# A change to a kernel

A Trainium2 kernel in Tile. Each change is traced through the code before it is run; then its result is given, and at the end why.

## The inputs

From the reference program:

~~~python
D_MODEL = 1024
BATCH = 1
SEQ = 1024
DEPTH = 2
GRID_W = 64
CTX_LEN = 256
HEAD_DIM = 64
N_GROUPS = 4
GROUP_W = D_MODEL // N_GROUPS
HEADS_A = GROUP_W // HEAD_DIM
KV_A = HEADS_A // 2
HEADS_B = GROUP_W // HEAD_DIM
KV_B = HEADS_B // 2
D_HYENA = GROUP_W
D_FNET = GROUP_W
FNET_GROUP_DIM = 64
FNET_GROUPS = D_FNET // FNET_GROUP_DIM
WINDOW = 128
BLOCK = 128
ROPE_THETA = 10000.0
HYENA_BANDS = 8
HYENA_EMB = 2 * HYENA_BANDS + 1
HYENA_HIDDEN = 64
HYENA_FAST_DECAY = 0.3
HYENA_SLOW_DECAY = 1.5
HYENA_TARGET = 1e-2
D_FF = ((8 * D_MODEL // 3 + 63) // 64) * 64
PROJ_SIZES = (HEADS_A * HEAD_DIM, KV_A * HEAD_DIM, KV_A * HEAD_DIM,
              HEADS_B * HEAD_DIM, KV_B * HEAD_DIM, KV_B * HEAD_DIM,
              3 * D_HYENA, D_FNET)
D_PROJ = sum(PROJ_SIZES)
DEEPNORM_ALPHA = (2 * DEPTH) ** 0.25
DEEPNORM_BETA = (8 * DEPTH) ** -0.25
LN_EPS = 1e-6
NEG_INF = -1e30
kernel_name = "hybrid_dit_parallel_groups"
~~~

The reference program's inputs, by name, type and shape:

~~~text
x: float32 [1, 1024, 1024]
c: float32 [1, 1024]
ctx: float32 [1, 256, 1024]
c_ctx: float32 [1024]
w_ada: float32 [2, 1024, 6144]
b_ada: float32 [2, 6144]
w_in: float32 [2, 1024, 2048]
sink_a: float32 [2, 4]
q_norm_g: float32 [2, 64]
k_norm_g: float32 [2, 64]
hy_conv_w: float32 [2, 3, 768]
hy_conv_b: float32 [2, 768]
hy_f_w1: float32 [2, 17, 64]
hy_f_b1: float32 [2, 64]
hy_f_freq: float32 [2, 64]
hy_f_w2: float32 [2, 64, 64]
hy_f_b2: float32 [2, 64]
hy_f_w3: float32 [2, 64, 512]
hy_skip: float32 [2, 256]
fnet_w: float32 [2, 256, 256]
fnet_b: float32 [2, 256]
out_norm_g: float32 [2, 1024]
w_out: float32 [2, 1024, 1024]
b_out: float32 [2, 1024]
ln1_g: float32 [2, 1024]
ln1_b: float32 [2, 1024]
ffn_w_up: float32 [2, 1024, 5504]
ffn_b_up: float32 [2, 5504]
ffn_conv_w: float32 [2, 3, 5504]
ffn_conv_b: float32 [2, 5504]
ffn_w_down: float32 [2, 2752, 1024]
ffn_b_down: float32 [2, 1024]
ln2_g: float32 [2, 1024]
ln2_b: float32 [2, 1024]
~~~

## The kernel

This version passes the check below. Parts that the changes do not touch are left out, as marked.

~~~python
import math
from contextlib import ExitStack
import numpy as np
import concourse.bass as bass
import concourse.bass_isa as bass_isa
import concourse.tile as tile
from concourse import mybir
from concourse._compat import with_exitstack
FT = mybir.dt.float32
FR = mybir.dt.float32r
F16 = mybir.dt.float16
BF = mybir.dt.bfloat16
I32 = mybir.dt.int32
AF = mybir.ActivationFunctionType
OP = mybir.AluOpType
AX = mybir.AxisListType
PSUM = bass.MemoryType.PSUM
# ... lines 18 to 24 left out
DFF = 2752
# ... lines 26 to 28 left out
GRP = 3
LAG = 1
TICKS = (3, 3, 1, 1)
RING = 8
DEPTH = 6
FS = (0, 8, 4, 2, 6, 1, 7, 3, 5)
NS = (0, 4, 2, 6, 1, 5, 3, 7)
FM = (2, 2)
# ... lines 37 to 42 stand in the diff
W0 = 7
E4 = "dve"
def bcast(ap, n=128):
    return bass.AP(tensor=ap.tensor, offset=ap.offset, ap=[[0, n]] + [list(d) for d in ap.ap])
class Kernel:
    def __init__(self, ctx, tc, a, dbg=None, upto=None):
        self.ctx, self.tc, self.nc, self.a = ctx, tc, tc.nc, a
        self.dbg = dbg or {}
        self.upto = upto
    def pool(self, name, es=None, bufs=1, space=None, side=None):
        kw = {} if space is None else {"space": space}
        if side:
            kw["side"] = side
        if space is not DRAM:
            kw["reuse_waits"] = "tile"
        return (es or self.ctx).enter_context(self.tc.tile_pool(name=name, bufs=bufs, **kw))
# ... lines 59 to 61 left out
    def pow2(self, bound, pool, name, least=2.0 ** -60, top=15):
        nc = self.nc
        n = bound.shape[1]
# ... lines 65 to 73 left out
    def most(self, mx, sp, name):
        nc = self.nc
        m = sp.tile([128, 2], FT, name=name + "mo")
        if mx.shape[1] > 1:
# ... lines 78 to 81 left out
    def root(self, sums, sp, name):
        nc = self.nc
        m = sp.tile([128, 3], FT, name=name + "rt")
        if sums.shape[1] > 1:
# ... lines 86 to 91 left out
    def split(self, hi, lo, src, scale, lo_eng="dve"):
        nc = self.nc
        if lo_eng == "pool":
            nc.vector.tensor_scalar(src, src, scale, None, op0=OP.mult)
            nc.scalar.activation(hi, src, AF.Copy)
            nc.gpsimd.tensor_tensor(lo, src, hi, op=OP.subtract)
            return
        nc.scalar.activation(hi, src, AF.Copy, scale=scale)
        nc.vector.scalar_tensor_tensor(lo, src, scale, hi, op0=OP.mult, op1=OP.subtract)
    def consts(self):
# ... lines 102 to 111 left out
        self.magic = p.tile([128, 1], FT, name="magic")
        nc.vector.memset(self.magic, 12582912.0)
        self.dram = self.pool("dram", space=DRAM)
        self.seqs = {0: [("x", 16, 0, 0), ("c", 4, 1024, 16)], 1: [("x", 16, 0, 0)]}
        self.KF = {(l, s): self.dram.tile([128, na // 2 + 1, 512], FT, name=f"KF{s}{l}")
                   for l in range(2) for s, na, _, _ in self.seqs[l]}
        self.xd = [self.dram.tile([L + LC, D], FT, name=f"xd{i}") for i in range(2)]
        self.wr = self.pool("wr", bufs=4)
        self.wp = self.pool("wp", bufs=4)
        self.sides = ("left", "right")
# ... lines 122 to 133 left out
    def raw(self, shape):
        t = self.wr.tile([128, 1024], FT, name="wraw")
        return t if shape is None else t.rearrange("p (a b) -> p a b", b=shape)
    def silu_c(self):
# ... lines 138 to 143 left out
        for r in range(2):
            nc.scalar.activation(self.cs[:, :, r], cr[:, r], AF.Silu)
        self.mod = [p.tile([128, 2, 48], FT, name=f"mod{l}") for l in range(2)]
        self.modd = [self.dram.tile([2, 6 * D], FT, name=f"modd{l}") for l in range(2)]
    def adaln(self, l, groups, sp, pp, tag):
        nc, a = self.nc, self.a
        for g in groups:
            bt = sp.tile([128, 512], FT, name="adb", bufs=1)
            nc.gpsimd.memset(bt, 0.0)
            src = a["b_ada"][l, g * 2048:(g + 1) * 2048].rearrange("(j n) -> j n", j=4)
            for j in range(4):
                for r in range(2):
                    nc.sync.dma_start(bt[32 * j + r:32 * j + r + 1, :], src[j:j + 1, :])
            ps = pp.tile([128, 512], FT, name=tag)
            for kt in range(8):
                for i in range(2):
                    w = self.raw(None)
# ... lines 161 to 166 left out
                yield
            row = self.row = sp.tile([128, 512], FT, name="adr", bufs=1)
            nc.vector.tensor_add(row, ps, bt)
            yield
# ... lines 171 to 173 left out
            pt = pp.tile([128, 4, 128], FT, name=tag)
            for i in range(4):
                nc.tensor.transpose(pt[:, i, :], row[:, i * 128:(i + 1) * 128], self.identf)
            for r in range(2):
                dst = self.mod[l][:, r, g * 16:(g + 1) * 16].rearrange("p (j i) -> p i j", j=4)
                nc.vector.tensor_copy(dst, pt.rearrange("p i (j q) -> p i j q", j=4)[:, :, :, r])
            yield
# ... lines 181 to 193 left out
    def normed(self, xn, xt, sp, eng="dve"):
# ... lines 195 to 197 left out
        if eng == "dve":
            nc.vector.tensor_scalar(xn, xt, mu, r, op0=OP.subtract, op1=OP.mult)
        else:
            nc.scalar.activation(xn, xt, AF.Identity, scale=r, bias=mv[:, 4:5])
    def normed_sums(self, xn, xt, sums, sp, tp):
        nc = self.nc
        mv = sp.tile([128, 5], FT, name="mvs")
        if sums.shape[1] == 2:
# ... lines 206 to 209 left out
        nc.scalar.activation(junk, xt, AF.Square, bias=mv[:, 0:1], accum_out=mv[:, 1:2])
# ... lines 211 to 213 left out
        nc.scalar.activation(xn, xt, AF.Identity, scale=mv[:, 3:4], bias=mv[:, 4:5])
# ... lines 215 to 222 left out
    def h_vectors(self, l, half, first=None):
# ... lines 224 to 228 left out
        if first:
            nc.vector.tensor_scalar(v[:, 0], sc, 1.0, first[0], op0=OP.add, op1=OP.mult)
            self.v = nc.vector.tensor_scalar(v[:, 1], sh, first[0], None, op0=OP.mult).ins
            return (v,) + first[1:]
# ... lines 233 to 239 left out
        S, inv = self.pow2(bb[:, 2:3], sp, "hvp" + i)
# ... lines 241 to 244 left out
    def turned(self, xns, kt, pp, tag, bufs):
        ps = pp.tile([128, 512], FT, name=tag, bufs=bufs)
# ... lines 247 to 249 left out
    def make_h(self, xns, hh, hl, t0, v, r, tp, pp, tag="hps", bufs=2, dve=False, xT=None):
        nc = self.nc
        n = len(xns) * 128
        for kt in range(8):
            ps = self.turned(xns, kt, pp, tag, bufs) if xT is None else xT[:, kt]
            s, b = v[:, 0, r, kt:kt + 1], v[:, 1, r, kt:kt + 1]
            hi = hh[:, kt, t0:t0 + n]
            nc.scalar.activation(hi, ps[:, :n], AF.Identity, scale=s, bias=b)
# ... lines 258 to 260 left out
            else:
                nc.scalar.activation(tmp[:, :n], ps[:, :n], AF.Identity, scale=s, bias=b)
            e = nc.vector if dve and kt % 2 else nc.gpsimd
            e.tensor_tensor(hl[:, kt, t0:t0 + n], tmp[:, :n], hi, op=OP.subtract)
    def begin(self, l):
        self.p1 = ExitStack()
        side = self.sides[0]
# ... lines 268 to 271 left out
    def start(self):
        nc = self.nc
        self.begin(0)
        self.bgp = self.pool("bgp", self.p2, bufs=3, space=PSUM, side=self.sides[1])
        with ExitStack() as es:
# ... lines 277 to 280 left out
            def norm(t, eng):
                xt = tp.tile([128, D], FT, name="xt", bufs=3)
                nc.sync.dma_start(xt, self.src(0, t))
# ... lines 284 to 289 left out
            for kt in range(8):
                nc.scalar.activation(xT[:, kt], self.turned(xns[:4], kt, self.mp, "hps", 2), AF.Copy)
            for i, _ in enumerate(self.adaln(0, (0,), tp, self.bgp, "bg")):
                if i == W0:
                    self.load_in(0, ORDER[0])
                elif i == 8:
                    first = self.h_first()
            self.hv = self.h_vectors(0, 0, first)
# ... lines 298 to 305 left out
    def load_w(self, src, width, p, sp, name, kts=8, act=False):
# ... lines 307 to 309 left out
        else:
            per = 2048 // width
            t = [self.wp.tile([128, 2048], F16, name="w16").rearrange("p (a b) -> p a b", b=width)
                 for _ in range(2 * kts // per)]
            hi, lo = t if len(t) == 2 else (t[0][:, :kts], t[0][:, kts:])
        n = max(1, kts * width // 1024)
        per = kts // n
        mx = sp.tile([128, n], FT, name=name + "mx")
        raws = []
        for i in range(n):
            raw = self.raw(width)
            self.lw = nc.sync.dma_start(raw, src[:, i * per:(i + 1) * per])
            if act:
                self.sumsq(mx[:, i:i + 1], raw, hi[:, i * per:(i + 1) * per])
            else:
                nc.vector.tensor_reduce(mx[:, i:i + 1], raw, axis=AX.XY, op=OP.max, apply_absolute_value=True)
            raws.append(raw)
        m2 = self.root(mx, sp, name) if act else self.most(mx, sp, name)
        S, inv = self.pow2(m2, sp, name + "p")
        for i in range(n):
            s = slice(i * per, (i + 1) * per)
# ... lines 331 to 335 left out
    def run(self, out):
        for l in range(2):
            self.l = l
            self.p2 = ExitStack()
            if l == 0:
                self.start()
            else:
                self.bgp = self.pool("bgp", self.p2, bufs=3, space=PSUM, side=self.sides[1])
# ... lines 344 to 350 left out
    def project(self, l):
        nc, a = self.nc, self.a
        A, B = self.sides
        nt = NT if l == 0 else NX
        self.gain_vectors(l)
        d = self.dram
# ... lines 357 to 365 left out
        with ExitStack() as eu:
            u = self.pool("bgu", eu, side=B).tile([128, nt, 256], FT, name="u")
# ... lines 368 to 371 left out
            self.bg = [self.filter_spectrum(l)]
            ef = es.enter_context(ExitStack())
            cp = self.pool("fmc", ef, side=A)
            tp = self.pool("fmt", ef, bufs=2, side=A)
            pp = self.mp
# ... lines 377 to 459 left out
    def tick(self, n=1):
        while n > 0 and self.bg:
            try:
                next(self.bg[0])
                n -= 1
            except StopIteration:
                self.bg.pop(0)
    def mm3(self, ps, ah, al, bh, bl, ks=range(8)):
# ... lines 468 to 472 left out
    def qkv_chunk(self, l, ch, hh, hl, whi, wlo, sc, zb, tp):
        nc, a = self.nc, self.a
        g, kv = ch // 2, ch % 2
        p, dst, pp = self.cp, self.qkv[g], self.mp
# ... lines 477 to 489 left out
        S, self.asc[ch] = self.pow2(b, p, "s" + i, least=1.0, top=10)
# ... lines 491 to 493 left out
        for t0 in range(0, nq, 4):
# ... lines 495 to 503 left out
            for t in range(t0, t0 + m, 2):
# ... lines 505 to 524 left out
                if t < NX:
                    src = tp.tile([128, 2, 256], FT, name="rope", bufs=1)[:, :, :w]
# ... lines 527 to 537 left out
                else:
                    src = z[:, :, 0:w]
# ... lines 540 to 579 left out
    def attend(self, l):
        nc = self.nc
        A, B = self.sides
        with ExitStack() as es:
            tp = self.pool("atm", es, bufs=2, side=A)
            pt = self.pool("atp", es, space=PSUM, side=A)
            po = self.pool("ato", es, space=PSUM, side=B)
            nt = NT if l == 0 else NX
            self.woe = ExitStack()
            wop = self.pool("wo", self.woe, side=B)
# ... lines 590 to 593 left out
            ap = self.pool("ata", es, side=B)
            ada = [self.adaln(y, (g,), ap, po, "ada") for y, g in ((0, 1), (0, 2), (1, 0), (1, 1), (1, 2))]
            wo = [self.load_wo(l, i, wop) for i in range(2)]
            self.bg = [ada[0], wo[0], ada[1], wo[1]] + ada[2:] if l == 0 else wo
            self.att_main(l, tp, pt, po)
    def att_main(self, l, tp, pt, pq):
# ... lines 600 to 605 left out
        def unit(ch, kv):
            s, d = {}, self.qkv[ch]
            for n, shape in (("qT", [128, 2, nq * 128]), ("kT", [128, NT * 128]), ("k2", [128, NT * 128]),
                             ("qlT", [128, 2, nq * 128]), ("ql", [128, 2, nq, 66]), ("vh", [128, NT, 65]),
                             ("vl", [128, NT, 64])):
                s[n] = tp.tile(shape, F16, name=n)
            hs = slice(2 * kv, 2 * kv + 2)
# ... lines 613 to 620 left out
            s["es"] = tp.tile([128, nq, 2], FT, name="es")
            return s
        def top(ch, h):
# ... lines 624 to 630 left out
            yield
            for t in range(nq):
# ... lines 633 to 639 left out
                for i, (k0, k1) in enumerate(parts):
# ... lines 641 to 650 left out
                    yield
# ... lines 652 to 655 left out
            nc.vector.tensor_scalar(m[:, 1], m[:, 0], al[:, 2:3], None, op0=OP.subtract)
# ... lines 657 to 659 left out
            if ch == 0:
# ... lines 661 to 663 left out
                nc.scalar.activation(s["es"][:, :, j], m[:, 0], AF.Exp, scale=al[:, 0:1])
            yield
            for t0, n in tgroups:
# ... lines 667 to 669 left out
                nc.scalar.activation(qlT[0:66, j, t0 * 128:(t0 + n) * 128], ps[:66, :n].rearrange("p a b -> p (a b)"),
                                     AF.Copy)
# ... lines 672 to 678 left out
        def scores(ch, h, b0, i, k, q0, q1):
# ... lines 680 to 683 left out
            c = slice((q0 - b0) * 128, (q1 - b0) * 128)
            masks = [(b, m) for b, m in ((k - 1, 1), (k + 1, 0)) if q0 <= b < q1] if ch == 0 and k < NX else []
            kb = slice(k * 128, (k + 1) * 128)
            qs = slice(q0 * 128, q1 * 128)
# ... lines 688 to 695 left out
            nc.scalar.activation(p32, ps[:, c], AF.Exp, scale=self.al[ch][:, 0:1])
            if i % 3 == 1:
                nc.scalar.activation(ph[:, c], p32, AF.Copy)
            else:
                nc.vector.tensor_copy(ph[:, c], p32)
            (nc.vector if i % 3 == 2 else nc.gpsimd).tensor_tensor(pl[:, c], p32, ph[:, c], op=OP.subtract)
# ... lines 702 to 712 left out
        def done(po, ch, h, b0, nb):
# ... lines 714 to 716 left out
                nc.vector.tensor_add(d, po[:, :nb, 64], s["es"][:, b0:b0 + nb, h % 2])
# ... lines 718 to 725 left out
            if h == 3:
                to = [self.oT[x][:, 2 * ch:2 * ch + 2, b0 * 128:(b0 + nb) * 128].rearrange("p i (c d) -> p i c d", c=nb)
                      for x in range(2)]
                self.bg.insert(0, self.finish(l, ch, og[ch], b0, nb, tp, pq, "po", to))
                self.tick()
                if (b0, nb) == blocks[-1]:
                    self.dump(f"og{ch}_{l}", og[ch])
        jobs = [(ch, h) for ch in (1, 0) for h in range(4)]
        for _ in top(*jobs[0]):
# ... lines 735 to 745 left out
        for n, (ch, h) in enumerate(jobs):
            ahead = top(*jobs[n + 1]) if n + 1 < len(jobs) else iter(())
            todo = [(b0, nb, keys_of(ch, b0)) for b0, nb in blocks]
            total = sum(len(k) for _, _, k in todo)
            at, steps, most = 0, 0, nq + 2 + NX * (jobs[min(n + 1, 7)][0] + 1)
            for b0, nb, keys in todo:
                blk = [None, ch, h, b0, nb, keys]
                for i, (k, q0, q1) in enumerate(keys):
# ... lines 754 to 759 left out
                    self.tick(TICKS[3])
        drain(0)
        self.tick(1000)
# ... lines 763 to 771 left out
        S, self.oinv = self.pow2(b[:, 1:2], p, f"gnp{l}")
        nc.vector.tensor_scalar(gn, gn, S, None, op0=OP.mult)
        self.gn = gn
    def finish(self, l, g, o, t0, n, tp, pp, tag, to=None):
        nc = self.nc
        ms = tp.tile([128, 2, 4], FT, name="gms", bufs=2)[:, :, :n]
        if True:
            for t in range(n):
                sq = tp.tile([128, 256], FT, name="gsq", bufs=1)
                nc.scalar.activation(sq, o[:, t0 + t], AF.Square, scale=1.0 / 16, accum_out=ms[:, 0, t:t + 1])
# ... lines 782 to 797 left out
        for t in range(n):
            if True:
                nc.scalar.activation(o[:, t0 + t], o[:, t0 + t], AF.Copy, scale=ms[:, 1, t:t + 1])
            else:
                nc.vector.tensor_scalar(o[:, t0 + t], o[:, t0 + t], ms[:, 1, t:t + 1], None, op0=OP.mult)
        yield
        for i in range(2):
            ps = pp.tile([128, 4, 128], FT, name=tag, bufs=3 if tag == "bg" else 2)
# ... lines 806 to 808 left out
            nc.scalar.activation(to[0][:, i], ps[:, :n], AF.Copy, scale=gs)
            nc.vector.scalar_tensor_tensor(to[1][:, i], ps[:, :n], gs, to[0][:, i], op0=OP.mult, op1=OP.subtract)
# ... lines 811 to 813 left out
    def row_bcast(self, pool, src, name):
        t = pool.tile([128, D], FT, name=name)
        self.nc.sync.dma_start(t, bcast(src))
# ... lines 817 to 820 left out
    def load_wo(self, l, i, p):
# ... lines 822 to 826 left out
        yield
    def out_proj(self, l):
        nc, a = self.nc, self.a
        A, B = self.sides
        nt = NT if l == 0 else NX
        self.h2e = ExitStack()
        h2 = self.pool("h2p", self.h2e, side=A)
        with ExitStack() as es:
            self.H2 = [h2.tile([128, 8, nt * 128], F16, name=n) for n in ("h2h", "h2l")]
            cp = self.pool("oc", es, side=A)
            sp = self.pool("os", es, bufs=4, side=A)
            tp = self.pool("ot", es, bufs=2, side=A)
            xp = self.pool("ox", es, bufs=5, side=A)
            op = self.pool("opp", es, bufs=2, space=PSUM, side=A)
            pp = self.pool("oph", es, bufs=2, space=PSUM, side=B)
            lg, lb = self.row_bcast(cp, a["ln1_g"][l], "rlg"), self.row_bcast(cp, a["ln1_b"][l], "rlb")
            v, self.h2inv, _ = self.h_vectors(l, 1)
# ... lines 844 to 846 left out
            def rows_of(r):
                if r not in rows:
                    g, gb = self.row_bcast(cp, self.modd[l][r, 2 * D:3 * D], "rgate"), cp.tile([128, D], FT, name="rgb")
                    bt = self.raw(None)
# ... lines 851 to 857 left out
            def first(t):
                gate, gb = rows_of(int(t >= NX))
                xt = self.raw(None)
                nc.sync.dma_start(xt, self.src(l, t))
                nc.vector.scalar_tensor_tensor(xt, xt, ALPHA, gb, op0=OP.mult, op1=OP.add)
                ps = op.tile([128, 1024], FT, name="ops")
                c = slice(t * 128, (t + 1) * 128)
# ... lines 865 to 877 left out
            def third(t0, n):
                self.make_h([xns[t] for t in range(t0, t0 + n)], *self.H2, t0 * 128, v, int(t0 >= NX), tp, pp, dve=t0 == 4)
            self.staged([8, 9] * (nt > NX) + list(range(NX)), first, second, third)
        self.woe.close()
    def src(self, l, t):
# ... lines 883 to 886 left out
    def ffn(self, l, out):
        nc, a = self.nc, self.a
        A, B = self.sides
        nt = NT if l == 0 else NX
        nn = nt * 128
        hh, hl = self.H2
        groups = [[21]] + [list(range(i, i + GRP)) for i in range(0, 21, GRP)]
        with ExitStack() as es:
            fp = self.pool("fa", es, side=B)
            acc = fp.tile([128, nt, D], FT, name="acc")
            cv = fp.tile([128, 43, 5], FT, name="cv")
            cb = fp.tile([128, 43], FT, name="cb")
            ed = fp.tile([128, 43, 2], FT, name="ed")
            bt = self.row_bcast(fp, a["ffn_b_down"][l], "bt")
            sp = self.pool("fs", es, bufs=4, side=B)
            gp = self.pool("fg", es, bufs=1, side=B)
# ... lines 903 to 909 stand in the diff
            nc.vector.tensor_add(cb, cv[:, :, 0], cv[:, :, 1])
            nc.vector.tensor_add(cb, cb, cv[:, :, 2])
            nc.vector.tensor_mul(cb, cb, cv[:, :, 4])
# ... lines 913 to 919 stand in the diff
                nc.vector.tensor_scalar(ws[:, 0:3], cv[:, col, 0:3], ws[:, 3:4], None, op0=OP.mult)
                parts = [(pp.tile([128, 1024], FT, name="ux"), 0, L)]
                if nt > NX:
                    parts.append((pp.tile([128, 512], FT, name="uc"), L, LC))
                runs = [(ps[:, o:o + min(512, n)], t0 + o, min(512, n)) for ps, t0, n in parts for o in range(0, n, 512)]
                for rs in ([[r] for r in runs[2:] + runs[:2]] if early else [runs]):
                    for kt in range(8):
                        for w, h, first, last in ((whi, hh, kt == 0, False), (whi, hl, False, False),
# ... lines 928 to 934 stand in the diff
                    nc.vector.scalar_tensor_tensor(d[:, 1:], ps[:, :n - 1], ws[:, 0:1], d[:, 1:],
                                                   op0=OP.mult, op1=OP.add)
                    nc.vector.scalar_tensor_tensor(d[:, :n - 1], ps[:, 1:n], ws[:, 2:3], d[:, :n - 1],
                                                   op0=OP.mult, op1=OP.add)
                    e = d[:, 0:n:n - 1]
                    nc.gpsimd.tensor_tensor(e, e, ed[:, col], op=OP.add)
                return u
            def down(t, ps, half, grp, g, w):
                gh, gl = g[int(t >= nh)]
                c = slice(t % nh * 128, t % nh * 128 + 128)
                hc = slice(half * 512, (half + 1) * 512)
# ... lines 946 to 952 left out
                        nc.tensor.matmul(ps, gh[:64, i, c], w[1][:64, i, hc], start=False, stop=e)
            def add(part, gi, grp, g, w, sc):
                for t in range(part * nh, part * nh + nh):
                    for half in range(2):
                        hc = slice(half * 512, (half + 1) * 512)
                        ps = dp.tile([128, 512], FT, name="dps")
                        down(t, ps, half, grp, g, w)
                        nc.vector.scalar_tensor_tensor(acc[:, t, hc], ps, sc, bt[:, hc] if gi == 0 else acc[:, t, hc],
# ... lines 961 to 987 stand in the diff
                self.allmax(m1[:, 1:2], m1[:, 0:1])
                S, ginv = self.pow2(m1[:, 1:2], sp, "gsp")
                nc.vector.tensor_mul(m1[:, 2:3], ginv, w[2])
                if before:
                    add(1, *before)
                g = []
                for part in range(2):
                    gh = gp.tile([128, GRP, nh * 128], F16, name=f"gh{part}")
                    gl = gp.tile([128, GRP, nh * 128], F16, name=f"gl{part}")
                    g.append((gh, gl))
                    for i, j in enumerate(grp):
                        src = gts[i][:, part * nh * 128:(part + 1) * nh * 128]
                        if j < 21:
                            self.split(gh[:, i], gl[:, i], src, S)
                        else:
                            self.split(gh[:64, i], gh[64:, i], src[:64], S[:64])
                if gi == len(groups) - 1:
# ... lines 1005 to 1010 stand in the diff
                self.begin(1)
                self.hv = self.h_vectors(1, 0)
            rp = self.pool("rc", es, side=B)
            tp = self.pool("rt", es, bufs=2, side=B)
            gate = self.gates(l, 5, rp)
            lg, lb = bt, self.row_bcast(rp, a["ln2_b"][l], "rlb")
            nc.sync.dma_start(lg, bcast(a["ln2_g"][l]))
            sums2 = {}
            def first(t):
                r = int(t >= NX)
                x2, sums = acc[:, t], sp.tile([128, 2], FT, name="rsum")
                xt = self.raw(None)
                nc.sync.dma_start(xt, self.xd[0][t * 128:(t + 1) * 128])
                for half in range(2):
                    hc = slice(half * 512, (half + 1) * 512)
                    ps = dp.tile([128, 512], FT, name="dps")
# ... lines 1027 to 1033 left out
            def second(t):
# ... lines 1035 to 1040 left out
                c = slice(t * 128, (t + 1) * 128)
                nc.sync.dma_start(self.xd[1][c] if l == 0 else out[0, c], x2)
                self.dump(f"x2_{l}_{t}", x2)
# ... lines 1044 to 1052 left out
            self.staged([8, 9] * (nt > NX) + list(range(NX)), first, second, third)
    def staged(self, order, first, second, third):
        late = None
        n = len(order)
        for i in range(n + LAG):
            if i < n:
                first(order[i])
# ... lines 1060 to 1069 left out
    def load_wd(self, l, grp, hl_pool, sp):
# ... lines 1071 to 1076 left out
        for i, j in enumerate(grp):
            k = 128 if j < 21 else 64
            raw = self.raw(None)
            for o in range(0, 128, k):
                nc.sync.dma_start(raw[o:o + k], a["w_down"][l, j * 128:j * 128 + k])
            nc.vector.tensor_reduce(mx[:, i:i + 1], raw, axis=AX.X, op=OP.max, apply_absolute_value=True)
            raws.append(raw)
        S, inv = self.pow2(self.most(mx[:, :n], sp, "wd"), sp, "wdp")
        for i, raw in enumerate(raws):
            self.split(hi[:, i], lo[:, i], raw, S)
# ... lines 1087 to 1097 stand in the diff
        w3 = wp.tile([128, 512], FT, name="w3")
        vec = wp.tile([128, 6], FT, name="vec")
        for s in range(2):
            h = slice(64 * s, 64 * s + 64)
            nc.sync.dma_start(w2[h], a["hy_f_w2"][l])
            nc.sync.dma_start(w3[h], a["hy_f_w3"][l])
            nc.sync.dma_start(vec[h, 0:3], a["k_hyvec"][l])
# ... lines 1105 to 1118 stand in the diff
                    nc.sync.dma_start(KN[s][:, i:i + 4], a["k_hydec"][:, d0 + i:d0 + i + 4])
        hids = {s: wp.tile([128, na * 64], FT, name="hid" + s) for s, na, _, _ in self.seqs[l]}
        todo = []
        for s, na, c0, _ in self.seqs[l]:
            for c in range(0, na * 64, 512):
                n = min(512, na * 64 - c)
                z = tp.tile([17, 2, 512], FT, name="z")
                nc.sync.dma_start(z[:, :, :n], a["k_hyz"][:, :, c0 + c:c0 + c + n])
                todo.append((z, hids[s][:, c:c + n], n))
# ... lines 1128 to 1145 stand in the diff
            nc.gpsimd.memset(hz, 0.0)
            nc.vector.tensor_copy(hz[:, 0:1], hid[0:64, 0:1])
            for i in range(na):
                half, j = divmod(i, na // 2)
                h = slice(64 * half, 64 * half + 64)
                ps = pp.tile([128, 512], FT, name="bg")[:, :256]
                nc.tensor.matmul(ps, hid[h, j * 128:(j + 1) * 128], w3[h, half * 256:(half + 1) * 256],
                                 start=True, stop=(i > 0))
                if i == 0:
                    nc.tensor.matmul(ps, hz, w3[0:64, 256:512], start=False, stop=True)
                nc.vector.tensor_mul(KN[s][:, i], ps, KN[s][:, i])
                if i % 2:
                    yield
            nc.vector.tensor_add(KN[s][0:1, 0], KN[s][0:1, 0], sk)
    def filter_spectrum(self, l):
        nc, a = self.nc, self.a
        add, sub = OP.add, OP.subtract
        B = self.sides[1]
        with ExitStack() as es:
# ... lines 1165 to 1180 stand in the diff
                    m = M(i)
                    ps = pp.tile([128, 512], FT, name="bg")
                    self.fwd(V, real, m, tp, ps)
                    kf = tp.tile([128, 512], FT, name="kf", bufs=2)
                    nc.scalar.activation(kf, ps, AF.Copy, scale=(1.0 if real else 2.0) / (128 * na))
                    nc.sync.dma_start(self.KF[l, s][:, c], kf)
                    yield
    def matrices(self, pool, name, src, n, g, bufs):
        m = [None]
        def get(i):
            if i % g == 0:
                k = min(g, n - i)
                m[0] = pool.tile([128, g, 2, 2, 128], FR, name=name, bufs=bufs)
                self.nc.gpsimd.dma_start(m[0][:, :k], src[:, i:i + k])
            return m[0][:, i % g, 0], m[0][:, i % g, 1]
        return get
    def dft16(self, e, o, tp, eng=None):
        nc = self.nc
        r, c1, c3 = math.sqrt(0.5), math.cos(math.pi / 8), math.cos(3 * math.pi / 8)
        add, sub, mul = OP.add, OP.subtract, OP.mult
        tt, st = self.tt, nc.vector.scalar_tensor_tensor
# ... lines 1202 to 1211 left out
        yield 0, V
        V = new()
        tt(V[:, 0], w[:, 0], w[:, 1], sub, eng)
        yield 8, V
# ... lines 1216 to 1218 left out
        yield 4, V
# ... lines 1220 to 1225 left out
        yield 2, V
# ... lines 1227 to 1229 left out
        yield 6, V
# ... lines 1231 to 1245 left out
        for i, (u, v) in enumerate(((1, 7), (3, 5))):
# ... lines 1247 to 1249 left out
            yield u, V
# ... lines 1251 to 1253 left out
            yield v, V
    def rot(self, F, x, y, c1, c3, tp, flip=False):
        nc = self.nc
        t = tp.tile([128, 2, 256], FT, name="rt")
        nc.scalar.activation(t[:, 0], y, AF.Copy, scale=c3)
        nc.vector.scalar_tensor_tensor(F[:, 0], x, c1, t[:, 0], op0=OP.mult, op1=OP.add)
        nc.scalar.activation(t[:, 1], x if flip else y, AF.Copy, scale=c3 if flip else c1)
        if flip:
            nc.vector.scalar_tensor_tensor(F[:, 1], y, c1, t[:, 1], op0=OP.mult, op1=OP.subtract)
        else:
            nc.vector.scalar_tensor_tensor(F[:, 1], x, c3, t[:, 1], op0=OP.mult, op1=OP.subtract)
    def dft4(self, e, o, tp, eng=None):
        for c, op in ((0, OP.add), (2, OP.subtract)):
            V = tp.tile([128, 2, 256], FT, name="V", bufs=2)
            self.tt(V[:, 0], e[:, 0], e[:, 1], op, eng)
            yield c, V
# ... lines 1270 to 1272 left out
        yield 1, V
    def fwd(self, v, real, M, sp, ps, bufs=2):
# ... lines 1275 to 1278 left out
        if real:
            nc.scalar.activation(hi[:, 1], v[:, 0], AF.Copy)
# ... lines 1281 to 1287 left out
        nc.scalar.activation(hi[:, 1:3], v, AF.Copy)
        nc.scalar.activation(hi[:, 0], v[:, 1], AF.Copy, scale=-1.0)
        nc.vector.tensor_sub(lo[:, 1:3], v, hi[:, 1:3].bitcast(FT))
        nc.scalar.activation(lo[:, 0], lo[:, 2].bitcast(FT), AF.Copy, scale=-1.0)
        n = 0
        for i, r in ((0, slice(1, 3)), (1, slice(0, 2))):
# ... lines 1294 to 1306 left out
    def hyena(self, l, oc):
        nc, a = self.nc, self.a
        add, sub, mul = OP.add, OP.subtract, OP.mult
        tt = self.tt
        pp = self.bgp
        with ExitStack() as es:
            tp = self.pool("hyt", es, side=self.sides[1])
            for s, na, _, _ in self.seqs[l]:
# ... lines 1315 to 1318 left out
                def back(i, c, real, ps):
                    T = N(i)
# ... lines 1321 to 1330 left out
                    nc.scalar.activation(hi[:, 0:2], P, AF.Copy)
                    tt(lo[:, 0:2], P, hi[:, 0:2].bitcast(FT), sub)
                    if not real:
                        nc.scalar.activation(hi[:, 2], P[:, 0], AF.Copy, scale=-1.0)
                        nc.scalar.activation(lo[:, 2], lo[:, 0].bitcast(FT), AF.Copy, scale=-1.0)
                    yield
                    qs = pp.tile([128, 2, 256], FT, name="bg")
                    self.inv(hi, lo, real, T, qs.rearrange("p a b -> p (a b)"))
                    n = 1 if real else 2
                    nc.scalar.activation(Q[:, c, :n], qs[:, :n], AF.Copy)
                    yield
# ... lines 1342 to 1344 left out
                for i, (c, V) in enumerate((self.dft16 if na == 16 else self.dft4)(u, u, tp)):
                    real = c in (0, h)
                    m = M(i)
                    ps = pp.tile([128, 2, 256], FT, name="bg")
                    self.fwd(V, real, m, tp, ps.rearrange("p a b -> p (a b)"), VB)
                    yield from late
                    late = back(i, c, real, ps)
                yield from late
# ... lines 1353 to 1361 left out
                while self.x0d is None:
                    yield
# ... lines 1364 to 1369 left out
            for t0 in range(0, NT if l == 0 else NX, 4):
                yield
                yield from self.finish(l, 2, oc, t0, min(4, (NT if l == 0 else NX) - t0), tp, pp, "bg")
    def idft16(self, y, Q, tp, eng=None):
        nc = self.nc
        r, c1, c3 = math.sqrt(0.5), math.cos(math.pi / 8), math.cos(3 * math.pi / 8)
        add, sub, mul = OP.add, OP.subtract, OP.mult
        tt, st = self.tt, nc.vector.scalar_tensor_tensor
        R, I = Q[:, :, 0], Q[:, :, 1]
# ... lines 1379 to 1395 left out
        nc.scalar.activation(x[:, 1], F[:, 0], AF.Copy, scale=r)
        nc.scalar.activation(x[:, 3], F[:, 1], AF.Copy, scale=-r)
# ... lines 1398 to 1431 left out
    def fnet(self, l):
        nc, a = self.nc, self.a
        add, sub, mul = OP.add, OP.subtract, OP.mult
        tt, st = self.tt, nc.vector.scalar_tensor_tensor
        r = math.sqrt(0.5)
        nt = NT if l == 0 else NX
        pp = self.bgp
        with ExitStack() as es:
            wp = self.pool("fnw", es, side=self.sides[1])
            tp = wp
            dc = wp.tile([128, 2, 64], FT, name="dc")
            nc.sync.dma_start(dc, a["k_dft64"])
            fw = wp.tile([128, 2, 256], FT, name="fw")
            nc.sync.dma_start(fw, a["fnet_w"][l].rearrange("(k p) n -> p k n", k=2))
            fb = wp.tile([128, 256], FT, name="fb")
            nc.sync.dma_start(fb, bcast(a["fnet_b"][l]))
            wh = wp.tile([128, 2, 512], FR, name="fwh")
            wl = wp.tile([128, 2, 512], FR, name="fwl")
            for kt in range(2):
                ps = pp.tile([128, 512], FT, name="bg")
                for g in range(2):
                    h = slice(64 * g, 64 * g + 64)
                    for i in range(2):
                        nc.tensor.matmul(ps[h, i * 256:(i + 1) * 256], dc[h, i], fw[h, kt], start=True, stop=True)
                nc.scalar.activation(wh[:, kt], ps, AF.Copy)
                nc.vector.tensor_sub(wl[:, kt], ps, wh[:, kt].bitcast(FT))
            yield
            zfh = wp.tile([128, 2, nt * 128], FR, name="f1")
            zfl = wp.tile([128, 2, nt * 128], FR, name="f2")
            nc.sync.dma_start(zfh.bitcast(FT), self.zfd[0])
            nc.sync.dma_start(zfl.bitcast(FT), self.zfd[1])
            Y = wp.tile([128, nt, 2, 256], FT, name="Y")
            for t in range(nt):
                ps = pp.tile([128, 512], FT, name="bg")
                c = slice(t * 128, (t + 1) * 128)
# ... lines 1467 to 1471 left out
                nc.scalar.activation(Y[:, t].rearrange("p a b -> p (a b)"), ps, AF.Copy)
                if t % 2:
                    yield
            od = wp.tile([128, nt, 256], FT, name="f1")
            O = wp.tile([128, 4, 2, 256], FT, name="f2")
# ... lines 1477 to 1479 left out
            def slot(V, c, t0, na):
# ... lines 1481 to 1486 left out
                nc.scalar.activation(hi, V, AF.Copy)
                tt(lo, V, hi.bitcast(FT), sub, nc.gpsimd)
                MH, ML = m
                yield
                ps = pp.tile([128, 512], FT, name="bg")[:, :256]
# ... lines 1492 to 1497 left out
            if nt > NX:
                for c, op in ((0, add), (1, sub)):
                    V = new()
                    tt(V, Y[:, 8], Y[:, 9], op)
                    yield from slot(V, c, NX, NCT)
            Z = Y[:, 0:8]
            tt(O, Z[:, 0:4], Z[:, 4:8], sub)
            tt(Z[:, 0:4], Z[:, 0:4], Z[:, 4:8], add)
            A, B, X, T = Z[:, 4:6], Z[:, 6:8], Z[:, 0:2], Z[:, 2:4]
            def quad(c0, c2, c4, c6):
                for c, op in ((c0, add), (c4, sub)):
                    V = new()
                    tt(V, A[:, 0], A[:, 1], op, nc.gpsimd)
                    yield from slot(V, c, 0, NX)
# ... lines 1512 to 1549 left out
def host_consts():
# ... lines 1551 to 1557 left out
    row, col = (t // 64).astype(f), (t % 64).astype(f)
# ... lines 1559 to 1591 left out
def host_layout(inp):
# ... lines 1593 to 1608 left out
    up = inp["ffn_w_up"].reshape(2, 8, 128, 2, DFF)
# ... lines 1610 to 1638 left out
~~~

## The check

Each version is built for the chip and then run in the instruction-level simulator with its race detector on. The run must end, and the outputs must be finite and agree with the reference within bounds. A version can fail by a data race, a semaphore race, a deadlock, NaN or inf, wrong values, a read of memory that it has not written, or a refusal by the build. The simulator fills memory that was never written with NaN and refuses most reads of bytes that still belong to an earlier tile. Tile gives a tile its slot at its first write; tiles of one tag take their slots in the order in which the code first writes them, while other ready work may be reordered; a deadlock over slots is found when the kernel is built. The race detector takes semaphore waits and drains, with what follows from them, as order. Queue order serves between TensorE's matmuls and transposes, except in the row-tile case below; on another engine it does not order a compute instruction's write after an earlier compute instruction's read, whatever the distance. It also counts as data races, when nothing orders them, two engines on one PSUM bank and 32-partition quadrant, reads included; two matmuls from different row tiles of one tiling mode into one bank and quadrant; and two Pool instructions in which different Q7 cores both read or both write the same 16 partitions, the cores being counted from each operand's start partition. A wait on an engine's compute instruction covers its earlier compute instructions. Most reads of SBUF or PSUM bytes last written under another tensor's name are refused, padding included.

## Change 1, to the kernel above

~~~diff
--- before.py
+++ after.py
@@ -37,6 +37,7 @@
 HM = (1, 2)
 SM = (2, 2)
 VB = 2
+FA = 1
 GV = (6, 7)
 LV = ()
 ORDER = (6, 5, 4, 7, 2, 3, 0, 1)
@@ -903,7 +904,7 @@
             wd = self.pool("fwd", es, bufs=2, side=B)
             dp = self.pool("fdp", es, bufs=2, space=PSUM, side=B)
             eup = es.enter_context(ExitStack())
-            tp = self.pool("ft", eup, bufs=3, side=A)
+            tp = self.pool("ft", eup, bufs=2, side=A)
             g3 = self.pool("fg3", eup, bufs=4, side=A)
             pp = self.pool("fp", eup, bufs=2, space=PSUM, side=A)
             nc.sync.dma_start(cv, a["k_ffcv"][l])
@@ -913,7 +914,7 @@
             nc.vector.tensor_add(cb, cb, cv[:, :, 3])
             for i in range(2):
                 nc.vector.scalar_tensor_tensor(ed[:, :, i], cv[:, :, 2 * i], -1.0, cv[:, :, 4], op0=OP.mult, op1=OP.mult)
-            def up(col, src, early=False):
+            def up(col, src, pool, early=False):
                 whi, wlo, winv = self.load_w(src, 128, None, sp, "up")
                 ws = sp.tile([128, 4], FT, name="ws")
                 nc.vector.tensor_mul(ws[:, 3:4], winv, self.h2inv)
@@ -928,7 +929,7 @@
                                                   (wlo, hh, False, kt == 7)):
                             for o, t0, n in rs:
                                 nc.tensor.matmul(o, w[:, kt], h[:, kt, t0:t0 + n], start=first, stop=last)
-                u = tp.tile([128, nn], FT, name="u")
+                u = pool.tile([128, nn], FT, name="u")
                 for ps, t0, n in parts:
                     d = u[:, t0:t0 + n]
                     nc.scalar.activation(d, ps[:, :n], AF.Identity, scale=ws[:, 1:2], bias=cb[:, col:col + 1])
@@ -961,27 +962,29 @@
                                                        op0=OP.mult, op1=OP.add)
             nh = nt // 2
             before = None
+            self.bg = [self.filter_ahead(1, self.pool("fha", es, side=B), dp)] if l == 0 else []
             for gi, grp in enumerate(groups):
                 gts = []
                 mx = sp.tile([128, GRP], FT, name="gmx")
                 for i, j in enumerate(grp):
-                    g32 = g3.tile([128, nn], FT, name="g32")
                     k = 128
                     if j < 21:
-                        ua = up(2 * j, a["w_up"][l, j, :, :, 0:128])
-                        ug = up(2 * j + 1, a["w_up"][l, j, :, :, 128:256])
-                        nc.scalar.activation(ua, ua, AF.Silu)
-                        nc.vector.tensor_mul(g32, ua, ug)
+                        g32 = up(2 * j, a["w_up"][l, j, :, :, 0:128], g3)
+                        ug = up(2 * j + 1, a["w_up"][l, j, :, :, 128:256], tp)
+                        nc.scalar.activation(g32, g32, AF.Silu)
+                        nc.vector.tensor_mul(g32, g32, ug)
                     else:
                         k = 64
-                        ua = up(42, a["w_upl"][l], True)
+                        g32 = up(42, a["w_upl"][l], g3, True)
                         ug = tp.tile([128, nn], FT, name="u")
-                        nc.scalar.activation(ug[0:64], ua[64:128], AF.Copy)
-                        nc.scalar.activation(ua[0:64], ua[0:64], AF.Silu)
-                        nc.vector.tensor_mul(g32[0:64], ua[0:64], ug[0:64])
+                        nc.scalar.activation(ug[0:64], g32[64:128], AF.Copy)
+                        nc.scalar.activation(g32[0:64], g32[0:64], AF.Silu)
+                        nc.vector.tensor_mul(g32[0:64], g32[0:64], ug[0:64])
                         nc.vector.memset(mx[:, i:i + 1], 0.0)
                     nc.vector.tensor_reduce(mx[:k, i:i + 1], g32[:k], axis=AX.X, op=OP.max, apply_absolute_value=True)
                     gts.append(g32)
+                    if gi >= FA:
+                        self.tick()
                 w = self.load_wd(l, grp, wd, sp)
                 m1 = sp.tile([128, 3], FT, name="gm1")
                 nc.vector.tensor_reduce(m1[:, 0:1], mx[:, :len(grp)], axis=AX.X, op=OP.max)
@@ -1005,6 +1008,7 @@
                     break
                 before = gi, grp, g, w, m1[:, 2:3]
                 add(0, *before)
+            self.tick(1000)
             eup.close()
             self.h2e.close()
             if l == 0:
@@ -1087,11 +1091,8 @@
         return hi, lo, inv
     def tt(self, out, x, y, op, eng=None):
         (eng or self.nc.vector).tensor_tensor(out, x, y, op=op)
-    def hyena_filter(self, l, KN, es, pp):
+    def filter_weights(self, l, wp):
         nc, a = self.nc, self.a
-        B = self.sides[1]
-        wp = self.pool("hfw", es, side=B)
-        tp = self.pool("hft", es, bufs=2, side=B)
         w1 = wp.tile([17, 64], FT, name="w1")
         nc.sync.dma_start(w1, a["hy_f_w1"][l])
         w2 = wp.tile([128, 64], FT, name="w2")
@@ -1105,14 +1106,66 @@
         nc.vector.tensor_scalar(vec[:, 3:4], vec[:, 2:3], 1.0 / (2 * math.pi), None, op0=OP.mult)
         for b in range(2):
             nc.vector.tensor_mul(vec[:, 4 + b:5 + b], vec[:, b:b + 1], vec[:, 3:4])
-        def sine(ps, dst, b):
-            n = dst.shape[1]
-            x = tp.tile([128, 512], FT, name="sx")[:, :n]
-            m = tp.tile([128, 512], FT, name="sm")[:, :n]
-            nc.scalar.activation(x, ps, AF.Identity, scale=vec[:, 3:4], bias=vec[:, 4 + b:5 + b])
-            nc.scalar.activation(m, x, AF.Identity, bias=self.magic)
-            nc.vector.scalar_tensor_tensor(x, m, 12582912.0, x, op0=OP.subtract, op1=OP.subtract)
-            nc.scalar.activation(dst, x, AF.Sin, scale=-6.283185)
+        sk = wp.tile([1, 256], FT, name="sk")
+        nc.sync.dma_start(sk, a["hy_skip"][l][None])
+        return w1, w2, w3, vec, sk
+    def hidden(self, w, lay, z, hid, ps, x, m):
+        nc = self.nc
+        w1, w2, _, vec, _ = w
+        for i in range(2):
+            h = slice(64 * i, 64 * i + 64)
+            if lay == 0:
+                nc.tensor.matmul(ps[h], w1, z[:, i], start=True, stop=True)
+            else:
+                nc.tensor.matmul(ps[h], w2[h], hid[h], start=True, stop=True)
+        nc.scalar.activation(x, ps, AF.Identity, scale=vec[:, 3:4], bias=vec[:, 4 + lay:5 + lay])
+        nc.scalar.activation(m, x, AF.Identity, bias=self.magic)
+        nc.vector.scalar_tensor_tensor(x, m, 12582912.0, x, op0=OP.subtract, op1=OP.subtract)
+        nc.scalar.activation(hid, x, AF.Sin, scale=-6.283185)
+    def filter_ahead(self, l, wp, dp):
+        nc, a = self.nc, self.a
+        w = self.filter_weights(l, wp)
+        w3, sk = w[2], w[4]
+        hid = wp.tile([128, 1024], FT, name="hid")
+        self.KE = self.dram.tile([128, 2, 8, 256], FT, name=f"KE{l}")
+        for c in (0, 512):
+            z = self.raw(512)[:17]
+            nc.sync.dma_start(z, a["k_hyz"][:, :, c:c + 512])
+            for lay in range(2):
+                t = self.raw(512)
+                self.hidden(w, lay, z, hid[:, c:c + 512], dp.tile([128, 512], FT, name="dps"), t[:, 0], t[:, 1])
+                yield
+        hz = wp.tile([64, 128], FT, name="hz")
+        nc.gpsimd.memset(hz, 0.0)
+        nc.vector.tensor_copy(hz[:, 0:1], hid[0:64, 0:1])
+        for j in range(0, 8, 2):
+            k = self.raw(256).rearrange("p (h q) c -> p h q c", h=2)
+            for h in range(2):
+                nc.sync.dma_start(k[:, h], a["k_hydec"][:, 8 * h + j:8 * h + j + 2])
+            for q in range(2):
+                ps = dp.tile([128, 512], FT, name="dps")
+                for h in range(2):
+                    o, r = ps[:, h * 256:(h + 1) * 256], slice(64 * h, 64 * h + 64)
+                    first = h == 0 and j + q == 0
+                    nc.tensor.matmul(o, hid[r, (j + q) * 128:(j + q + 1) * 128], w3[r, h * 256:(h + 1) * 256],
+                                     start=True, stop=not first)
+                    if first:
+                        nc.tensor.matmul(o, hz, w3[0:64, 256:512], start=False, stop=True)
+                nc.vector.tensor_mul(k[:, :, q], ps.rearrange("p (h c) -> p h c", h=2), k[:, :, q])
+            if j == 0:
+                nc.vector.tensor_add(k[0:1, 0, 0], k[0:1, 0, 0], sk)
+            e = self.raw(256).rearrange("p (h q) c -> p h q c", h=2)
+            self.tt(e[:, 0], k[:, 0], k[:, 1], OP.add)
+            self.tt(e[:, 1], k[:, 0], k[:, 1], OP.subtract)
+            nc.sync.dma_start(self.KE[:, :, j:j + 2], e)
+            yield
+    def hyena_filter(self, l, KN, es, pp):
+        nc, a = self.nc, self.a
+        B = self.sides[1]
+        wp = self.pool("hfw", es, side=B)
+        tp = self.pool("hft", es, bufs=2, side=B)
+        w = self.filter_weights(l, wp)
+        w3, sk = w[2], w[4]
         with self.tc.issue_after(self.last):
             for s, na, _, d0 in self.seqs[l]:
                 for i in range(0, na, 4):
@@ -1128,18 +1181,10 @@
                 if len(todo) == 2 or c + n == na * 64:
                     for lay in range(2):
                         for z, hid, n in todo:
-                            ps = pp.tile([128, 512], FT, name="bg")
-                            for i in range(2):
-                                h = slice(64 * i, 64 * i + 64)
-                                if lay == 0:
-                                    nc.tensor.matmul(ps[h, :n], w1, z[:, i, :n], start=True, stop=True)
-                                else:
-                                    nc.tensor.matmul(ps[h, :n], w2[h], hid[h], start=True, stop=True)
-                            sine(ps[:, :n], hid, lay)
+                            x, m = [tp.tile([128, 512], FT, name=q)[:, :n] for q in ("sx", "sm")]
+                            self.hidden(w, lay, z[:, :, :n], hid, pp.tile([128, 512], FT, name="bg")[:, :n], x, m)
                             yield
                     todo = []
-        sk = wp.tile([1, 256], FT, name="sk")
-        nc.sync.dma_start(sk, a["hy_skip"][l][None])
         for s, na, _, _ in self.seqs[l]:
             hid = hids[s]
             hz = wp.tile([64, 128], FT, name="hz" + s)
@@ -1165,16 +1210,22 @@
             pp = self.bgp
             kp = self.pool("flk", es, side=B)
             KN = {s: kp.tile([128, na, 256], FT, name="KN" + s) for s, na, _, _ in self.seqs[l]}
-            with ExitStack() as e2:
-                yield from self.hyena_filter(l, KN, e2, pp)
+            if l == 0:
+                with ExitStack() as e2:
+                    yield from self.hyena_filter(l, KN, e2, pp)
+            else:
+                nc.sync.dma_start(KN["x"].rearrange("p (h j) c -> p h j c", h=2), self.KE)
             tp = self.pool("flt", es, side=B)
             for s, na, _, _ in self.seqs[l]:
                 k = KN[s]
                 self.dump(f"kn{s}_{l}", k)
                 h = na // 2
-                o = tp.tile([128, h, 256], FT, name="o" + s)
-                self.tt(o, k[:, :h], k[:, h:], sub)
-                self.tt(k[:, :h], k[:, :h], k[:, h:], add)
+                if l == 0:
+                    o = tp.tile([128, h, 256], FT, name="o" + s)
+                    self.tt(o, k[:, :h], k[:, h:], sub)
+                    self.tt(k[:, :h], k[:, :h], k[:, h:], add)
+                else:
+                    o = k[:, h:]
                 M = self.matrices(tp, "M", a["k_mf"], h + 1, *FM)
                 for i, (c, V) in enumerate((self.dft16 if na == 16 else self.dft4)(k, o, tp)):
                     real = c in (0, h)
~~~

### Trace

1. Hunks in order.
- a. `FA = 1`.
- b. Pool "ft" goes from bufs 3 to 2.
- c. `up` takes a `pool` and allocates `u` from it.
- d. `self.bg` gets `filter_ahead(1, "fha", dp)` for l == 0. The gate tile now comes from `up(..., g3)` under tag "u" and is worked in place. `tick()` runs per column for gi >= 1.
- e. `self.tick(1000)` before `eup.close()`.
- f. `filter_weights` is split out and `sk` moves into it. `hidden` replaces `sine`. The new `filter_ahead` uses "wraw" slots, "dps" PSUM tiles, `hid`, `hz` and the DRAM tile `KE`.
- g. `hyena_filter` calls `hidden` and loses its own `sk` load.
- h. `filter_spectrum` for l == 1 loads `KN["x"]` from `KE`, with `o = k[:, h:]`.

2. Slots of "fg3" and "ft". A group holds at most GRP = 3 tiles in `gts`, and the next group's first `up` takes the fourth slot. The next slot needs a tile whose last reader is `self.split(...)`, written earlier in the code, so no cycle forms. In "ft" only `ug` is left, one live tile at a time, freed by `tensor_mul(g32, g32, ug)`. Two slots are enough.

3. In-place gate, j < 21: Silu on `g32`, then `g32 * ug`, the same values as before. For j = 21, `ug[0:64]` is copied from `g32[64:128]` and rows 0:64 are then overwritten. `split(gh[:64, i], gh[64:, i], src[:64], S[:64])` reads only rows 0:64, all written under "u". No unwritten bytes are read.

4. Pool "fha" is opened on `es`, side B, after `eup` was entered. The `eup` pools sit on side A, and `dp` (side B, PSUM) lives until `es` closes. "fha" holds `hid` 4096 B, `w3` 2048 B, `sk` 1024 B, `hz` 512 B and small tiles, about 8.5 KiB per partition, while "ft" gives back 5120 B. The full total cannot be formed from the printed lines, so this stays an open build risk.

5. Tick count. Groups 1 to 7 give 21 ticks. `filter_ahead` yields 4 times in the c loop and 4 times in the j loop, so it ends during group 3 (ticks 7 to 9). `tick(1000)` then finds an empty list.

6. "wraw" slots (bufs 4) across a yield. Tick 1 takes `z` and `t`. `z` is read only for lay == 0, inside the same tick, so it is not held over the yield. Each `t` dies at the Sin. In the j loop `k` and `e` both die within the tick. `load_w` for width 128 has n = 1, and `load_wd` holds 3 tiles, with no tick between their load and their split. No slot cycle appears.

7. `hidden`, lay 0. `z = self.raw(512)[:17]` has shape [17, 2, 512], matching `k_hyz[:, :, c:c+512]`. `w1` is [17, 64] at partition 0. Both matmuls use the same row tile and write `ps[0:64]` and `ps[64:128]`, which are different quadrants. For lay 1, `w2[0:64]` writes `ps[0:64]` and `w2[64:128]` writes `ps[64:128]`. The row tiles differ, but quadrants 0-1 and 2-3 are disjoint, so the conflict rule is not met. The activation reads all 128 partitions by 512 columns, and all of them are written.

8. The j loop, first trip, j = 0, q = 0. `ps = dp.tile([128, 512], FT, name="dps")` is 2 KiB per partition, exactly one bank.
- h = 0: `o = ps[:, 0:256]`, lhsT `hid[0:64, 0:128]`, rhs `w3[0:64, 0:256]`. K = 64 at start partition 0, M = 128, so all four quadrants are written. `first` is true, so `matmul(o, hz, w3[0:64, 256:512])` follows from the same row tile.
- h = 1: `o = ps[:, 256:512]`, lhsT `hid[64:128, 0:128]`, rhs `w3[64:128, 256:512]`. K = 64 at start partition 64, again all four quadrants, same bank.

9. Are these two matmuls ordered? They come from row tiles 0 and 64 of one tiling mode (64 rows by 128 columns) and write one bank on the same quadrants. The Trainium skill, "PSUM — Partial Sum Buffer", states that different row tiles may not access one bank at the same time and that software must synchronise them. It also reports a measured collision error for such a pair. The check counts this pair as a data race, and queue order does not serve across row tiles. In the printed code nothing stands between the two: the `tensor_mul` that reads `ps` comes after the h loop, and the two halves are disjoint columns with no data dependency. Tile gives two TensorE instructions queue order only. The inputs `hid`, `w3` and `hz` are ready before either matmul, so no wait on them separates the pair. The passing loop differs exactly here: it calls `pp.tile([128, 512], FT, name="bg")[:, :256]` once per `i`, so each row tile gets its own PSUM tile. This is a bank conflict.

10. A similar form in the passing code needs resolving. In `fnet`, `matmul(ps[h, i*256:(i+1)*256], dc[h, i], fw[h, kt])` uses two row tiles in one bank. There the output partitions follow `h`, so g = 0 writes quadrants 0-1 and g = 1 writes quadrants 2-3. The new loop writes `ps[:, ...]` on 128 partitions from both row tiles, which is the case the rule names.

11. Middle and last trips. j = 4, q = 1 uses `hid[r, 640:768]`, and j = 6, q = 1 uses `hid[r, 896:1024]`, inside 1024 columns. Every one of the 8 `ps` tiles repeats the pair of step 9.

12. Written-bits. The h = 0 group is complete (`stop=True` on the `hz` matmul) before h = 1's `start=True` clears the bank's bits. Only bits are cleared and the data stays, so the values would be right if the pair were ordered.

13. Indices. The old code had i = 8·half + j with `k_hydec[:, d0 + i]` and d0 = 0 for "x". The new `k[:, h]` takes `8h + j : 8h + j + 2`, which agrees. `sk` goes onto `k[0:1, 0, 0]` at j == 0 after the multiply, as before. `e[:, 0]` is the sum and `e[:, 1]` the difference. They are stored to `KE[:, :, j:j+2]` for j = 0, 2, 4, 6, which covers all 8 entries.

14. Layer 1 reload. `KN["x"]` viewed as (h j) puts sums in 0:8 and differences in 8:16, and `o = k[:, 8:]` matches the old `o`. `seqs[1]` has only "x". How `dft16` uses `e` and `o` lies in lines left out. `KE` is fully written in layer 0's ffn before this read.

15. Weighing. The conflict of step 9 comes from the program's structure and occurs on every schedule, first at tick 5 in layer 0's ffn. The only fault that could come earlier is a build refusal for SBUF space (step 4), which the printed lines cannot decide, and the net growth is about 3.5 KiB. The forecast is a data race: two matmuls from row tiles 0 and 64 into one "dps" bank.

Verdict before the run: it fails with a data race (chance of passing: 10 in 100).

### Result

The version failed with a data race.

~~~text
PsumBankConflict: PSUM bank conflict (core 0): PE WRITE(dps_11887) and the earlier PE WRITE(dps_11887) both use PSUM bank 6, partitions 0-31, and nothing orders them: the earlier instruction is PE instruction #11080 and engine PE is only synchronized with PE instructions through #10792. PSUM collision: two Tensor Engine matmuls from different row tiles (stationary operands at SBUF partitions 0 and 64, tiling mode 64x128) write the same PSUM bank quadrant (partitions 0-127 and 0-127) without ordering. The PE array runs different row tiles of one tiling mode concurrently; on trn2 this is NRT error 1004 (PSUM_COLLISION) at 4 or more fp32 columns per matmul and silently wrong sums at 1-2 columns.
Prior Instruction I-11889 :  PE Matmult out=[dt.float32@dps_11887_set:[[512, 128], [1, 256]]] in=[dt.float32@w3_10826_set+256:[[512, 64], [1, 256]], dt.float32@hz_11881_set:[[128, 64], [1, 128]]] start_tensor_calc=False stop_tensor_calc=True tile_size=(64, 128) tile_position=(0, 0)  update:S[PE_49]+=2
Current Instruction I-11890 :  PE Matmult wait:S[DMAHW4_49]>=784 out=[dt.float32@dps_11887_set+256:[[512, 128], [1, 256]]] in=[dt.float32@w3_10826_set+33024:[[512, 64], [1, 256]], dt.float32@hid_10839_set+65536:[[1024, 64], [1, 128]]] start_tensor_calc=True stop_tensor_calc=True tile_size=(64, 128) tile_position=(64, 0)  update:S[PE_49]++1
~~~

## Trying a fix

Step 9 of the trace found this. Tile dps_11887 is the `ps` of j = 0, q = 0. I-11889 is the `hz` matmul at tile_position (0, 0), and I-11890 is the h = 1 matmul at (64, 0). Both write bank 6 and nothing orders them. A repair must give each row tile its own bank.

~~~diff
--- before.py
+++ after.py
@@ -1143,8 +1143,8 @@
             for h in range(2):
                 nc.sync.dma_start(k[:, h], a["k_hydec"][:, 8 * h + j:8 * h + j + 2])
-            for q in range(2):
+            for h in range(2):
                 ps = dp.tile([128, 512], FT, name="dps")
-                for h in range(2):
-                    o, r = ps[:, h * 256:(h + 1) * 256], slice(64 * h, 64 * h + 64)
+                for q in range(2):
+                    o, r = ps[:, q * 256:(q + 1) * 256], slice(64 * h, 64 * h + 64)
                     first = h == 0 and j + q == 0
                     nc.tensor.matmul(o, hid[r, (j + q) * 128:(j + q + 1) * 128], w3[r, h * 256:(h + 1) * 256],
@@ -1152,5 +1152,5 @@
                     if first:
                         nc.tensor.matmul(o, hz, w3[0:64, 256:512], start=False, stop=True)
-                nc.vector.tensor_mul(k[:, :, q], ps.rearrange("p (h c) -> p h c", h=2), k[:, :, q])
+                nc.vector.tensor_mul(k[:, h], ps.rearrange("p (q c) -> p q c", q=2), k[:, h])
             if j == 0:
                 nc.vector.tensor_add(k[0:1, 0, 0], k[0:1, 0, 0], sk)
~~~

Each "dps" tile now takes matmuls of one row tile only, and its halves hold q = 0 and 1. A reused slot waits for the `tensor_mul` that read it, which waited for its matmuls. Still two tiles per j and 512 columns each; no space is added. The `hz` group ends before q = 1 clears the bits. What remains is a fault hidden later, in the `KE` store or the layer 1 reload, and steps 13 and 14 find those sound. Chance of passing: 86 in 100.

The patched version passed the check.

The passing run confirms the cure: each `ps` tile of the j loop now belongs to one row tile. The fix text says this of each "dps" tile, which is too wide: in `hidden`, lay 1 still writes one "dps" tile from row tiles 0 and 64, but on disjoint quadrants. The patched version was not run on a chip. "A repair must give each row tile its own bank" is too strong, since an enforced order between the two matmuls would also have served. The patch adds no explicit wait and gives up no part of the change. The run shows no second fault behind the first, and the code shows no other place to mend.

## Why change 1 failed

The rule is in the Trainium skill, "PSUM — Partial Sum Buffer": matmuls from different row tiles of one tiling mode may not write one bank and quadrant unsynchronised. At 256 columns per matmul, a chip would report error 1004 where the two overlap (not run).

Before the change, layer 1's filter also went through `hyena_filter`, where these matmuls are protected by a fresh "bg" tile per `i`.

The trace in hindsight. Steps 8 and 9 decided it, by the true cause: they gave the tile, both row tiles, the tiling mode and the trip.

One claim in step 9 is false: "`hid`, `w3` and `hz` are ready before either matmul, so no wait on them separates the pair". `w3[64:128]` has its own DMA and is first read at h = 1, and I-11890 carries a wait on a DMA semaphore, likely for it. That wait gives no order against I-11889, so the finding stands.

Step 4's sum is too high: `hid`, `w3`, `sk`, `hz`, `w1`, `w2` and `vec` hold 8216 B per partition, about 8.0 KiB and not 8.5, so the net growth in step 15 is about 3.0 KiB and not 3.5. The space doubt is settled, since both versions built and ran. Step 14 rested in part on left-out `dft16` lines. The patched version keeps that code and passes.

To carry over. When matmuls from different row tiles of one tiling mode (here operands that start at partitions 0 and 64) write one PSUM bank, at the same or at other columns, check whether their output partitions share a quadrant. If they do and nothing orders them, give each row tile its own PSUM tile or enforce an order between them.
